# A change to a kernel

A Trainium2 kernel in raw Bass. Each change is traced through the code before it is run; then its result is given, and at the end why.

## The inputs

From the reference program:

~~~python
D_MODEL = 2048
BATCH = 1
SEQ = 512
DEPTH = 1
D_MIX = D_MODEL
HEAD_DIM = 64
RWKV_WIDTH = D_MIX // 2
FOX_WIDTH = D_MIX - RWKV_WIDTH
RWKV_HEADS = RWKV_WIDTH // HEAD_DIM
FOX_HEADS = FOX_WIDTH // HEAD_DIM
DECAY_LORA = max(32, int(round(1.8 * D_MODEL ** 0.5 / 32)) * 32)
ICLR_LORA = max(32, int(round(1.8 * D_MODEL ** 0.5 / 32)) * 32)
GATE_LORA = max(32, int(round(0.6 * D_MODEL ** 0.8 / 32)) * 32)
RWKV_COLS = 3 * RWKV_WIDTH + DECAY_LORA + ICLR_LORA + GATE_LORA
FOX_COLS = 3 * FOX_WIDTH + FOX_HEADS
N_IN = RWKV_COLS + FOX_COLS
D_FF = -(-(8 * D_MODEL) // (3 * 256)) * 256
PLE_DIM = 256
BLOCK_Q = 128
RMS_EPS = 1e-6
GN_EPS = 64e-5
kernel_name = "rwkv7_fox_hybrid_layer"
~~~

The reference program's inputs, by name, type and shape:

~~~text
x: float32 [1, 512, 2048]
p: float32 [1, 1, 512, 256]
attn_norm_g: float32 [1, 2048]
w_in: float32 [1, 2048, 6608]
shift_mu: float32 [1, 3520]
w0: float32 [1, 1024]
w2: float32 [1, 96, 1024]
a0: float32 [1, 1024]
a2: float32 [1, 96, 1024]
g2: float32 [1, 256, 1024]
k_k: float32 [1, 1024]
k_a: float32 [1, 1024]
r_k: float32 [1, 16, 64]
lnx_g: float32 [1, 1024]
lnx_b: float32 [1, 1024]
q_norm_g: float32 [1, 64]
k_norm_g: float32 [1, 64]
fgate_b: float32 [1, 16]
w_out: float32 [1, 2048, 2048]
ffn_norm_g: float32 [1, 2048]
w_gate: float32 [1, 2048, 5632]
w_up: float32 [1, 2048, 5632]
w_down: float32 [1, 5632, 2048]
ple_proj: float32 [1, 256, 2048]
ple_norm_g: float32 [1, 2048]
ple_gate_norm_g: float32 [1, 2048]
ple_gate_w: float32 [1, 2048, 2048]
ple_gate_b: float32 [1, 2048]
~~~

## The kernel

This version passes the check below. Parts that the changes do not touch are left out, as marked.

~~~python
import math
import concourse.bass as bass
from concourse import mybir
F32 = mybir.dt.float32
F32R = mybir.dt.float32r
BF16 = mybir.dt.bfloat16
U32 = mybir.dt.uint32
ALU = mybir.AluOpType
ACT = mybir.ActivationFunctionType
AX = mybir.AxisListType
P = 128
SEQ = 512
D_MODEL = 2048
KT = D_MODEL // P
HALF = KT // 2
TT = SEQ // P
HD = 64
GROUPS = 4
GH = 4
LORA = 96
LORA_SLABS = 4
GROUP_SLABS = 12
IN_SLABS = LORA_SLABS + GROUPS * GROUP_SLABS
OUT_SLABS = D_MODEL // P
D_FF = 5632
CHUNKS = 4
CF = D_FF // P // CHUNKS
DOWN_HALVES = (6, CF - 6)
N_OUT = IN_SLABS
N_FFN = N_OUT + OUT_SLABS
CHUNK_SLABS = 2 * CF + OUT_SLABS
N_PROJ = N_FFN + CHUNKS * CHUNK_SLABS
PROJ_SLABS = 2
PROJ_TILES = 8
N_GATE = N_PROJ + PROJ_SLABS
TILE_GATE = N_PROJ + PROJ_SLABS * PROJ_TILES
CH = 64
SB = 16
LEVELS = 2
NC = SEQ // CH
ROUND_AT, SUBTRACT_AT = ((0, 8), (0, 3)), ((0, 8), (2, 4))
ITEMS_START, ITEM_STEPS = 5, 5
PARTS = {"scores": 0, "exp": 1, "scale": 2, "turn": 7, "values": 9}
GRAM_SLOTS = (1, 3, 5, 7)
SOLVE_SLOT, SOLVE_RATE = 19, 2
X_SLOTS, D_SLOTS = (42, 47), (44, 49)
CHAIN_SLOT, CHAIN_STEP = 52, 5
U_AT, STATE_AT = 2, 3
NORM_X, NORM_FFN, NORM_GATE, NORM_E = 1, 2, 3, 4
DECAY = math.exp(-0.5)
RMS_EPS, GN_EPS = 1e-6, 64e-5
C_ID, C_ONE, C_BLK, C_I64, C_MASK, C_LEVEL = 0, P, 2 * P, 3 * P, 3 * P + CH, 3 * P + 3 * CH
C_I16 = C_LEVEL + 2 * LEVELS * CH
C_COL = C_I16 + SB * SB
PAR = {}
# ... lines 56 to 58 left out
N_PAR = sum(w for _, w in PAR.values())
MU_K, MU_R, MU_V, K_K, K_A, R_K, W0, A0, LN_G, LN_B = range(10)
NG_PAR = 10
def after(eng, sem, value):
    if not (isinstance(value, int) and value <= 0):
        eng.wait_ge(sem, value)
def layer(nc, d):
    sems = {}
    def S(name):
        if name not in sems:
            sems[name] = nc.alloc_semaphore(name)
        return sems[name]
    scratch = {}
    def own_wait(eng, place=1):
        t = scratch[eng.engine]
        if eng.engine == mybir.EngineType.DVE:
            nc.vector.memset(t[:, place:place + 1], 0.0)
        elif eng.engine == mybir.EngineType.Pool:
            nc.gpsimd.tensor_tensor(t[:, place:place + 1], t[:, 0:1], t[:, 0:1], ALU.add)
        else:
            nc.scalar.activation(t[:, 1:2], t[:, 0:1], ACT.Copy)
    f32 = lambda name, shape: nc.dram_tensor(name, shape, F32)
# ... lines 81 to 85 left out
    def sb(name, shape, dt=F32):
        size = math.prod(shape[1:]) * (2 if dt == BF16 else 4)
        t = nc.alloc_sbuf_tensor_at(name, shape, dt, offset=at[0])
        at[0] += (size + 31) // 32 * 32
        assert at[0] <= nc.sbuf_usable_end, (name, at[0], nc.sbuf_usable_end)
        return t
# ... lines 92 to 144 left out
    AR = sb("AR", [P, 2, 2, SEQ])
    B_t = sb("B_t", [P, 2, SEQ])
    K_t = sb("K_t", [P, 2, SEQ])
    bonus = sb("bonus", [P, 2, SEQ])
    v_st = sb("v_st", [P, NC, 2, HD])
# ... lines 150 to 154 left out
    fv_tok = sb("fv_tok", [P, TT, 2 * P])
    small = sb("small", [P, 64])
    o_t = sb("o_t", [P, 2, SEQ])
    overlay = at[0]
    sg_t = sb("sg_t", [P, SEQ])
    a_t = sb("a_t", [P, SEQ])
    d_t = sb("d_t", [P, SEQ])
    pi_t = sb("pi_t", [P, SEQ])
    cf = sb("cf", [P, 2, SEQ])
    at[0] = overlay
    acc_x = sb("acc_x", [P, 2, SEQ])
    at[0] = overlay
    M_t = sb("M_t", [P, NC, 2, 2, 2 * CH])
    after_keys = at[0]
    at[0] = overlay + 4 * 4 * SEQ
    probs_T = [sb("probs_T_even", [P, TT, SEQ])]
    assert at[0] == after_keys
    probs = sb("probs", [P, 2, SEQ])
    probs_T.append(sb("probs_T_odd", [P, TT, SEQ]))
    at[0] = after_keys
    VT_t = sb("VT_t", [P, 4 * NC, CH])
    V_t, T_t = VT_t[:, 0:2 * NC, :], VT_t[:, 2 * NC:4 * NC, :]
    levels_at = at[0] - 4 * 2 * NC * CH
    blocks_at = at[0]
    X_t = sb("X_t", [P, 2 * NC, CH])
# ... lines 180 to 186 left out
    bk_tok = sb("bk_tok", [P, 2, 2, HD])
    R0_t = sb("R0_t", [P, 2, HD])
    U_t = sb("U_t", [P, 2, HD])
    psum = [nc.alloc_psum_tensor(f"bank{i}", [P, SEQ], F32) for i in range(8)]
    aux, b3, b4, b5, b6, b7 = psum[2:]
    def gain_of(name):
        a, w = PAR[name]
        return par[:, a:a + w]
    def const(c, n=P):
        return consts[:, c:c + n]
    def repeated(c, width, count):
        return consts[:, c:c + width].unsqueeze(1).to_broadcast([P, count, width])
    ident = consts[:, C_I64:C_I64 + CH]
    CB_RMS, CB_GN, CB_KK = range(3)
# ... lines 201 to 205 left out
    def load_slab(sp, n, src, cols=(HALF * P, HALF * P), start=0):
        for half in range(2):
            after(sp, lo_ready, 2 * n + half - 1)
            sp.dma_start(raw[:, half, 0:cols[half]], src[:, sum(cols[:half]):sum(cols[:half + 1])]
                         ).then_inc(raw_landed[half], 16)
    def round_slab(act, n, par2, cols=(HALF * P, HALF * P), halves=(0, 1)):
        for half in halves:
            act.wait_ge(raw_landed[half], 16 * (n + 1))
            after(act, weights_used, 2 * n + half - 3)
            nc.scalar.activation(w_hi[:, ring_slots(par2, half), 0:cols[half]], raw[:, half, 0:cols[half]],
                                 ACT.Copy).then_inc(hi_ready, 1)
    def subtract_slab(dve, n, par2, cols=(HALF * P, HALF * P), halves=(0, 1)):
        for half in halves:
            dve.wait_ge(hi_ready, 2 * n + half + 1)
            s = ring_slots(par2, half)
            nc.vector.tensor_tensor(w_lo[:, s, 0:cols[half]], raw[:, half, 0:cols[half]],
                                    w_hi[:, s, 0:cols[half]].bitcast(F32), ALU.subtract).then_inc(lo_ready, 1)
    def three_products(out, s, col, x_hi, x_lo, start, stop, between=()):
        w_h, w_l = w_hi[:, s, col:col + P], w_lo[:, s, col:col + P]
        nc.tensor.matmul(out, w_h, x_hi, start=start, stop=False, skip_group_check=True)
        for _ in between:
            pass
        nc.tensor.matmul(out, w_h, x_lo, start=False, stop=False, skip_group_check=True)
        return nc.tensor.matmul(out, w_l, x_hi, start=False, stop=stop, skip_group_check=True)
# ... lines 230 to 232 left out
        for half in range(2):
# ... lines 234 to 237 left out
                if input_ready is not None:
                    input_ready(kt)
                last = three_products(psum[par2][:], ring_slots(par2, half), k * P, x_hi[:, kt, :], x_lo[:, kt, :],
                                      kt == 0, kt == sum(kts) - 1, burst)
                kt += 1
            last.then_inc(weights_used, 1)
    bank_b = [b3, b4, b5, b6, b7]
    s_bank = [b3, b4]
    pt_bank = [b5, b6]
    hp = lambda j: slice(HD * (j % 2), HD * (j % 2) + HD)
    tok = lambda tt: slice(tt * P, (tt + 1) * P)
    chunk = lambda c: slice(c * CH, (c + 1) * CH)
    def both_heads(out, weights, moving, start, stop, done=None):
        for h in range(2):
            ins = nc.tensor.matmul(out[hp(h)], weights[hp(h)], moving[hp(h)], start=start, stop=stop,
                                   skip_group_check=True)
            if done is not None:
                ins.then_inc(done, 1)
    def pe_rwkv_prep(pe, s, kt, g):
        ft, kind = s // 3, s % 3
        f = 2 * g + ft
        if kind == 0 and kt == 8:
            if ft == 0:
                pe.wait_ge(S("g_weights_landed"), 32 * (g + 1))
                pe.wait_ge(S("tanh_ready"), 1)
                pe.wait_ge(S("xa_ready"), 1)
                if not (isinstance(g, int) and g == 0):
# ... lines 265 to 275 left out
        if kind == 1 and kt == 5:
            pe.wait_ge(S("k_square_ready"), f + 1)
            pe.wait_ge(S("a_ready"), f + 1)
            nc.tensor.matmul(aux[:], const(C_BLK), t1[:], start=True, stop=True).then_inc(S("k_sum_done"), 1)
        if kind == 2 and kt == 4:
            pe.wait_ge(S("rk_ready"), f + 1)
            pe.wait_ge(S("k_sum_ready"), f + 1)
            nc.tensor.matmul(aux[:], const(C_BLK), t1[:], start=True, stop=True).then_inc(S("bonus_done"), 1)
        if s == 3 and kt == 4:
            yield from pe_values(pe, 2 * g)
    def pe_values(pe, f):
        pe.wait_ge(S("v_mixed"), f + 1)
        pe.wait_ge(S("bonus_ready"), f + 1)
        yield
        for c in range(NC):
            both_heads(aux[:, chunk(c)], t2[:, chunk(c)], ident, True, True, S("v_turned") if c == NC - 1 else None)
    def pe_fox_values(pe, g, ft):
        pe.wait_ge(tile_evacuated, LORA_SLABS + GROUP_SLABS * g + GROUP_SLABS - 1 + ft)
        for tt in range(TT):
            last = nc.tensor.transpose(aux[:, tok(tt)], u_t[:, 1 + tt * P:1 + (tt + 1) * P], const(C_ID))
        last.then_inc(S("fox_v_turned"), 1)
    def pe_fox_prep(pe, s, kt, g):
# ... lines 298 to 303 left out
        if c < 4:
# ... lines 305 to 307 left out
            else:
                pe.wait_ge(S("fox_rstd_ready"), 4 * g + c)
            nc.tensor.matmul(aux[:], const(C_BLK), t1[:], start=True, stop=True).then_inc(S("fox_sum_done"), 1)
        else:
            pe.wait_ge(S("fox_rstd_ready"), 4 * g + 4)
# ... lines 313 to 342 left out
    def attention_item(s, kt, part):
        st = KT * s + kt - ITEMS_START - PARTS[part]
        return st // ITEM_STEPS if st % ITEM_STEPS == 0 and 0 <= st < 4 * TT * ITEM_STEPS else None
    def pe_attention(pe, s, kt, gp):
# ... lines 347 to 374 left out
        if q is not None and q % (2 * TT) == 2 * TT - 1:
# ... lines 376 to 380 left out
            if j == 3:
                pe.wait_ge(S("o_ready"), 2 * gp + 1)
            for kb in range(TT):
                for head in (j - 1, j):
                    ins = nc.tensor.matmul(b7[hp(head), kb * P:SEQ], fv_tok[:, kb, head * HD:(head + 1) * HD],
                                           probs_T[head % 2][:, kb, kb * P:SEQ], start=kb == 0, stop=kb == TT - 1,
                                           skip_group_check=True)
                    if kb == TT - 1:
                        ins.then_inc(S("pv_done"), 1)
    slot_of = lambda s, kt: KT * (s - 6) + kt
    gram_bank, level_bank, v_bank, y_bank = (b3, b4, b5, b6), (b3, b4), (b5, b6), (b4, b5)
    halves_of = [range(half * NC, (half + 1) * NC) for half in range(2)]
    all_keys = M_t[:].rearrange("p c f n k -> p (c f) n k")[:, :, 0, 0:CH]
    keys_of = lambda i: all_keys[:, i, :]
    column = lambda i: slice(i % NC * CH, (i % NC + 1) * CH)
    def chain_step(st):
        c, k = (st - CHAIN_SLOT) // CHAIN_STEP, (st - CHAIN_SLOT) % CHAIN_STEP
        return (c, k) if 0 <= c < NC else (None, None)
    def pe_grams(pe, st, g):
        if st not in GRAM_SLOTS:
            return
        p = GRAM_SLOTS.index(st)
        if p == 0:
            pe.wait_ge(S("K_ready"), 2 * g + 2)
            pe.wait_ge(S("R_ready"), 2 * g + 2)
        if p < 2 and not (isinstance(g, int) and g == 0):
            pe.wait_ge(S("probs_ready"), 16 * g)
            pe.wait_ge(S("probs_T_ready"), 16 * g)
        if p >= 2:
            pe.wait_ge(S("M_ready"), NC * g + 2 * p - 2)
        yield
        for c in (2 * p, 2 * p + 1):
            for i, (ft, lhs) in enumerate(((0, B_t), (0, K_t), (1, B_t), (1, K_t))):
                both_heads(gram_bank[c % 4][:, tok(i)], lhs[:, ft, chunk(c)], AR[:, ft, :, chunk(c)], True, True,
                           S("grams_done") if i == 3 else None)
    def pe_levels(pe, st, g):
        if st in X_SLOTS:
            m = X_SLOTS.index(st)
            if m == 0:
                pe.wait_ge(S("solved_landed"), 128 * (g + 1))
            else:
                pe.wait_ge(S("T_ready"), 2 * g + 2)
            yield
            for half in range(2):
                for i in halves_of[half]:
                    both_heads(level_bank[half][:, column(i)], keys_of(i), T_t[:, i, :], True, True,
                               S("X_done") if i % NC == NC - 1 else None)
        if st in D_SLOTS:
            m = D_SLOTS.index(st)
            if m > 0:
                pe.wait_ge(S("V_ready"), 4 * g + 2)
            pe.wait_ge(S("X_ready"), 4 * g + 2 * m + 2)
            yield
            if m == 0:
                for half in range(2):
                    for i in halves_of[half]:
                        both_heads(level_bank[half][:, column(i)], V_t[:, i, :], X_t[:, i, :], True, True,
                                   S("dT_done") if i % NC == NC - 1 else None)
            for half in range(2):
                for i in halves_of[half]:
                    both_heads(v_bank[half][:, column(i)], X_t[:, i, :], V_t[:, i, :], True, True,
                               S("dV_done") if i % NC == NC - 1 else None)
    def pe_chain(pe, st, g):
# ... lines 444 to 447 left out
        entering = state[:, c % 2]
        if k == 0:
            if c == 0:
                pe.wait_ge(S("V_ready"), 4 * g + 4)
                pe.wait_ge(S("v_st_ready"), 2 * g + 2)
                if not (isinstance(g, int) and g == 0):
                    pe.wait_ge(S("o_ready"), 2 * g)
            else:
                pe.wait_ge(S("state_ready"), (NC - 1) * g + c)
            if c >= 2:
                pe.wait_ge(S("Y_ready"), b - 1)
            yield
            for ft in range(2):
                if c > 0:
                    both_heads(b3[:, chunk(ft)], AR[:, ft, 0, chunk(c)], entering[:, ft, :], ft == 0, False)
                both_heads(b3[:, chunk(ft)], M_t[:, c, ft, 1, 0:CH], v_st[:, c, ft, :], c == ft == 0, True,
                           S("R0_done") if ft == 1 else None)
            for i, (lhs, ft) in enumerate(((B_t, 0), (B_t, 1), (K_t, 0), (K_t, 1))):
                if c < NC - 1:
                    both_heads(b7[:, chunk(i)], lhs[:, ft, chunk(c)], ident, True, True,
                               S("bk_turned") if i == 3 else None)
            for ft in range(2):
                if c > 0:
                    both_heads(y_bank[c % 2][:, chunk(ft)], entering[:, ft, :], AR[:, ft, 1, chunk(c)], ft == 0,
                               False)
                both_heads(y_bank[c % 2][:, chunk(ft)], v_st[:, c, ft, :], M_t[:, c, ft, 1, CH:2 * CH],
                           c == ft == 0, False)
        if k == U_AT:
            pe.wait_ge(S("R0_ready"), b + 1)
            yield
            for ft in range(2):
                both_heads(b3[:, chunk(2 + ft)], V_t[:, 2 * c + ft, :], R0_t[:, ft, :], ft == 0, True,
                           S("U_done") if ft == 1 else None)
        if k == STATE_AT:
            pe.wait_ge(S("U_ready"), b + 1)
            if c < NC - 1:
                pe.wait_ge(S("bk_tok_ready"), (NC - 1) * g + c + 1)
            yield
            if c < NC - 1:
                for ft in range(2):
                    both_heads(b6[:, chunk(ft)], bk_tok[:, 0, ft, :], U_t[:, ft, :], ft == 0, False)
                    both_heads(b6[:, chunk(ft)], bk_tok[:, 1, ft, :], v_st[:, c, ft, :], False, True,
                               S("state_step_done") if ft == 1 else None)
            for ft in range(2):
                both_heads(y_bank[c % 2][:, chunk(ft)], U_t[:, ft, :], M_t[:, c, ft, 0, CH:2 * CH], False, True,
                           S("Y_done") if ft == 1 else None)
    def pe_recurrence(pe, s, kt, g):
        yield from pe_grams(pe, slot_of(s, kt), g)
        yield from pe_levels(pe, slot_of(s, kt), g)
        yield from pe_chain(pe, slot_of(s, kt), g)
    def act_rwkv_prep(act, s, kt, g):
        ft, kind = s // 3, s % 3
        f = 2 * g + ft
        gp_col = lambda c: g_par[:, ft, c:c + 1]
        if kind == 0 and kt == 8:
            act.wait_ge(S("z_done"), f + 1)
            act.wait_ge(S("g_par_landed"), 16 * (g + 1))
            nc.scalar.activation(sg_t[:], aux[:], ACT.Sigmoid, bias=gp_col(W0)).then_inc(S("sigmoid_z_ready"), 1)
# ... lines 506 to 526 left out
        if kind == 2 and kt == 5:
            act.wait_ge(S("bonus_done"), f + 1)
            if not (isinstance(g, int) and g == 0):
                act.wait_ge(S("y_plus_bonus"), 2 * g)
            nc.scalar.activation(bonus[:, ft, :], aux[:], ACT.Copy).then_inc(S("bonus_ready"), 1)
        if s == 3 and kt == 5:
            act_values(act, g, 0)
    def act_values(act, g, ft):
        act.wait_ge(S("v_turned"), 2 * (2 * g + ft + 1))
        nc.scalar.activation(v_st[:, :, ft, :], aux[:].rearrange("p (t c) -> p t c", t=NC), ACT.Copy
                             ).then_inc(S("v_st_ready"), 1)
    def act_fox_values(act, gf, ft):
        act.wait_ge(S("fox_v_turned"), gf + 1)
        nc.scalar.activation(fv_tok[:, :, tok(ft)], aux[:].rearrange("p (t c) -> p t c", t=TT), ACT.Copy
                             ).then_inc(S("fox_v_tok_ready"), 1)
# ... lines 542 to 556 left out
    def act_finish(act, s, kt, gp):
# ... lines 558 to 561 left out
        if kt in (2, 3):
            ft = kt - 2
            act.wait_ge(S("y_centered"), 2 * gp + ft + 1)
            nc.scalar.activation((t1, t2)[ft][:], AR[:, ft, 1, :], ACT.Square).then_inc(S("y_squared"), 1)
        if kt == 6:
            for ft in range(2):
# ... lines 568 to 594 left out
    by_chunk = lambda ap: ap.rearrange("p (f c) -> p f c", c=CH)
    def act_recurrence(act, s, kt, g):
        st = slot_of(s, kt)
        c, k = chain_step(st)
        if st in X_SLOTS:
            m = X_SLOTS.index(st)
            for half in range(2):
                act.wait_ge(S("X_done"), 2 * (4 * g + 2 * m + half + 1))
                nc.scalar.activation(X_t[:, half * NC:(half + 1) * NC, :], by_chunk(level_bank[half][:]), ACT.Copy
                                     ).then_inc(S("X_ready"), 1)
        if k == 0:
            act.wait_ge(S("R0_done"), 2 * (NC * g + c + 1))
            nc.scalar.activation(R0_t[:], by_chunk(b3[:, 0:2 * CH]), ACT.Copy).then_inc(S("R0_ready"), 1)
            if c < NC - 1:
                act.wait_ge(S("bk_turned"), 2 * ((NC - 1) * g + c + 1))
                nc.scalar.activation(bk_tok[:].rearrange("p n f c -> p (n f) c"), by_chunk(b7[:, 0:4 * CH]), ACT.Copy
                                     ).then_inc(S("bk_tok_ready"), 1)
        if k == U_AT:
            act.wait_ge(S("U_done"), 2 * (NC * g + c + 1))
            nc.scalar.activation(U_t[:], by_chunk(b3[:, 2 * CH:4 * CH]), ACT.Copy).then_inc(S("U_ready"), 1)
        if k == STATE_AT:
            act.wait_ge(S("Y_done"), 2 * (NC * g + c + 1))
            nc.scalar.activation(AR[:, :, 1, chunk(c)], by_chunk(y_bank[c % 2][:, 0:2 * CH]), ACT.Copy
                                 ).then_inc(S("Y_ready"), 1)
    def evacuate(dve, n, par2):
        dve.wait_ge(weights_used, 2 * n + 2)
        return nc.vector.tensor_tensor(u_t[:, 1:SEQ + 1], psum[par2][:], rstd_x[:], ALU.mult)
    def dve_arrival_rwkv(dve, s, g):
        n = LORA_SLABS + GROUP_SLABS * g + s - 1
        ft, kind = (s - 1) // 3, (s - 1) % 3
# ... lines 625 to 647 left out
        if kind == 1:
# ... lines 649 to 656 left out
            dve.wait_ge(S("rk_ready"), f + 1)
            nc.vector.tensor_tensor(AR[:, ft, 1, :], AR[:, ft, 1, :], d_t[:], ALU.mult).then_inc(S("R_ready"), 1)
        if kind == 2:
            nc.vector.scalar_tensor_tensor(out=t2[:], in0=t1[:], scalar=gp_col(MU_V), in1=u_t[:, 1:SEQ + 1],
# ... lines 661 to 664 left out
    def dve_rwkv_prep(dve, s, kt, g):
        ft, kind = s // 3, s % 3
        f = 2 * g + ft
        gp_col = lambda c: g_par[:, ft, c:c + 1]
        if kind == 0 and kt == 9:
            dve.wait_ge(S("sigmoid_z_ready"), f + 1)
            after(dve, S("R_ready"), f)
            for c in range(NC):
                ins = nc.vector.tensor_tensor_scan(d_t[:, chunk(c)], ones[:, 0:CH], sg_t[:, chunk(c)], 0.0, ALU.mult,
                                                   ALU.add)
            ins.then_inc(S("scan_step"), 1)
            dve.wait_ge(S("scan_step"), 2 * f + 1)
            d3 = d_t[:].rearrange("p (t c) -> p t c", t=NC)
            nc.vector.tensor_copy(mid[:], d3[:, :, CH // 2 - 1]).then_inc(S("scan_step"), 1)
            dve.wait_ge(S("scan_step"), 2 * f + 2)
            nc.vector.tensor_tensor(d3, d3, mid[:].unsqueeze(2).to_broadcast([P, NC, CH]), ALU.subtract
# ... lines 681 to 695 left out
        if kind == 1 and kt == 10:
            dve.wait_ge(S("key_step"), 6 * f + 2)
            nc.vector.tensor_tensor(t1[:], t1[:], a_t[:], ALU.mult).then_inc(S("key_step"), 1)
            dve.wait_ge(S("key_step"), 6 * f + 3)
            nc.vector.tensor_tensor(B_t[:, ft, :], t1[:], pi_t[:], ALU.mult).then_inc(S("key_step"), 1)
        if kind == 1 and kt == 11:
            nc.vector.tensor_scalar(a_t[:], a_t[:], -1.0, gp_col(K_A), ALU.add, ALU.mult
# ... lines 703 to 706 left out
        if kind == 1 and kt == 12:
            dve.wait_ge(S("key_step"), 6 * f + 6)
            nc.vector.tensor_tensor(K_t[:, ft, :], t2[:], pi_t[:], ALU.mult).then_inc(S("K_ready"), 1)
    def dve_arrival_fox(dve, s, g):
        n = LORA_SLABS + GROUP_SLABS * g + s - 1
        c = s - 7
        if c >= 1:
            if c <= 4:
                dve.wait_ge(S("fox_qk_ready"), 4 * g + c)
        if c == 5:
            dve.wait_ge(S("fox_v_turned"), 2 * g + 1)
        evacuate(dve, n, (s - 1) % 2).then_inc(tile_evacuated, 1)
    def dve_fox_prep(dve, s, kt, g):
        c = s - 7
        if 0 <= c < 4 and kt == 6:
            dve.wait_ge(S("fox_rstd_ready"), 4 * g + c + 1)
            dst, gain = (q_aug, qg8) if c < 2 else (k_aug, gain_of("k_g"))
            for hh in range(2):
                ps = slice(HD * hh, HD * hh + HD)
                ins = nc.vector.scalar_tensor_tensor(out=dst[0:HD, 2 * (c % 2) + hh, :], in0=u_t[ps, 1:SEQ + 1],
                                                     scalar=gain[ps, :], in1=t2[ps, :], op0=ALU.mult, op1=ALU.mult)
            ins.then_inc(S("fox_qk_ready"), 1)
    def dve_finish(dve, s, kt, gp):
        if s != 0:
# ... lines 731 to 754 left out
    def dve_attention(dve, s, kt, gp):
# ... lines 756 to 766 left out
        if q is not None and q % (2 * TT) == 2 * TT - 1:
            j = q // TT
            dve.wait_ge(S("pv_done"), 4 * gp + j + 1)
            if j == 1:
                dve.wait_ge(S("o_stored"), 32 * gp + 1)
            nc.vector.tensor_copy(o_t[:, j // 2, :], b7[:]).then_inc(S("o_ready"), 1)
    LN_SLOT = 9
    def level_mask(m, lower):
        return repeated(C_LEVEL + (2 * m + lower) * CH, CH, NC).bitcast(U32)
    def dve_recurrence(dve, s, kt, g):
        st = slot_of(s, kt)
        if st == LN_SLOT:
            nc.vector.tensor_copy(ln_par[:], g_par[:, :, LN_G:LN_B + 1]).then_inc(S("ln_kept"), 1)
        for c in range(NC):
            if st == GRAM_SLOTS[c // 2] + c % 2:
                dve.wait_ge(S("grams_done"), 2 * (NC * g + c + 1))
                dve.wait_ge(S("M_cleared"), NC * g + c + 1)
                own_wait(dve, 1 + c % 4)
                nc.vector.copy_predicated(M_t[:, c].rearrange("p f n c -> p (f n) c"),
                                          repeated(C_MASK, 2 * CH, 4).bitcast(U32),
                                          gram_bank[c % 4][:].rearrange("p (n c) -> p n c", n=4)
                                          ).then_inc(S("M_ready"), 1)
        half_of = lambda t, half: t[:, half * NC:(half + 1) * NC, :]
        last_step = SOLVE_RATE * (st - SOLVE_SLOT + 1)
        for j in range(max(1, last_step - SOLVE_RATE + 1), min(last_step, SB - 2) + 1):
            n = SB - 1 - j
            outer = outer_t[:, 0:j * n].rearrange("p (r c) -> p r c", c=n)
            if j == 1:
                dve.wait_ge(S("blocks_landed"), 16 * (g + 1))
            else:
                dve.wait_ge(S("solve_step"), 28 * g + 2 * j - 2)
            nc.vector.tensor_tensor(outer, block_t[:, 0:j, j:j + 1].to_broadcast([P, j, n]),
                                    block_t[:, j:j + 1, j + 1:SB].to_broadcast([P, j, n]), ALU.mult
# ... lines 800 to 809 left out
        if st in D_SLOTS:
            m = D_SLOTS.index(st)
            for half in range(2):
                if m == 0:
                    dve.wait_ge(S("dT_done"), 2 * (2 * g + half + 1))
                    own_wait(dve, 1 + half)
                    nc.vector.copy_predicated(half_of(T_t, half), level_mask(m, 1), by_chunk(level_bank[half][:])
                                              ).then_inc(S("T_ready"), 1)
            for half in range(2):
                dve.wait_ge(S("dV_done"), 2 * (4 * g + 2 * m + half + 1))
                own_wait(dve, 3 + half)
                nc.vector.copy_predicated(half_of(V_t, half), level_mask(m, 0), by_chunk(v_bank[half][:])
                                          ).then_inc(S("V_ready"), 1)
        c, k = chain_step(st)
        if k == STATE_AT and c < NC - 1:
            dve.wait_ge(S("state_step_done"), 2 * ((NC - 1) * g + c + 1))
            if c > 0:
                dve.wait_ge(S("carried_ready"), (NC - 2) * g + c)
            for ft in range(2):
# ... lines 829 to 831 left out
                else:
                    ins = nc.vector.scalar_tensor_tensor(out=state[:, (c + 1) % 2, ft, :], in0=b6[:, chunk(ft)],
                                                         scalar=scale, in1=carried[:, ft, :], op0=ALU.mult,
                                                         op1=ALU.add)
            ins.then_inc(S("state_ready"), 1)
    def pool_rwkv_prep(pool, s, kt, g):
        if s % 3 == 0 and kt == 11:
            pool.wait_ge(S("d_ready"), 2 * g + s // 3 + 1)
            nc.gpsimd.tensor_tensor(sg_t[:], d_t[:], sg_t[:], ALU.subtract).then_inc(S("d_prev_ready"), 1)
    def pool_attention(pool, s, kt, gp):
        q = attention_item(s, kt, "scale")
        if q is not None:
            n = (q % TT + 1) * P
            pool.wait_ge(S("rsum_ready"), 16 * gp + q + 1)
            own_wait(pool, 1 + q % 2)
            nc.gpsimd.tensor_scalar(probs[:, q % 2, 0:n], probs[:, q % 2, 0:n], small[:, 12 + q % 2:13 + q % 2],
                                    1.0, ALU.mult, ALU.mult).then_inc(S("probs_normed"), 1)
    def pool_clear(pool, c, g):
        if c == 0:
            pool.wait_ge(S("K_ready"), 2 * g + 2)
            pool.wait_ge(S("R_ready"), 2 * g + 2)
            own_wait(pool, 4)
        if c == NC // 2:
            pool.wait_ge(S("c_stored"), 32)
            if not (isinstance(g, int) and g == 0):
                pool.wait_ge(S("pv_done"), 4 * g)
            own_wait(pool, 5)
        nc.gpsimd.memset(M_t[:, c], 0.0).then_inc(S("M_cleared"), 1)
    def pool_recurrence(pool, s, kt, g):
        st = slot_of(s, kt)
        if st < NC // 2:
            pool_clear(pool, NC // 2 + st, g)
        if st in (4, 5):
            nc.gpsimd.memset((V_t, T_t)[st - 4], 0.0).then_inc(S("blocks_cleared"), 1)
        c, k = chain_step(st)
        if k == 0 and 0 < c < NC - 1:
            pool.wait_ge(S("state_ready"), (NC - 1) * g + c)
            own_wait(pool, 3)
            for ft in range(2):
                ins = nc.gpsimd.tensor_scalar(carried[:, ft, :], state[:, c % 2, ft, :], st_scale[:, ft, c:c + 1],
                                              1.0, ALU.mult, ALU.mult)
            ins.then_inc(S("carried_ready"), 1)
    def dve_arrival_lora(dve, m):
        if m == 0:
# ... lines 876 to 910 left out
    def act_arrival_lora(act, m):
        if m == 0:
            act.wait_ge(S("lora_mixed"), 1)
            nc.scalar.activation(tanh_w[0:LORA, :], t2[0:LORA, :], ACT.Tanh).then_inc(S("tanh_ready"), 1)
            fs = slice(LORA, LORA + 16)
            act.wait_ge(S("forget_step"), 2)
            nc.scalar.activation(cf[fs, 1, :], cf[fs, 1, :], ACT.Exp, scale=-1.0).then_inc(S("forget_log_step"), 1)
            act.wait_ge(S("forget_log_step"), 1)
            nc.scalar.activation(cf[fs, 1, :], cf[fs, 1, :], ACT.Ln, bias=1.0).then_inc(S("forget_log_step"), 1)
        if m >= 2:
            act.wait_ge(S("lora_mixed"), m)
            nc.scalar.activation(sig_g[:, m - 2, :], t2[:], ACT.Sigmoid).then_inc(S("sig_g_ready"), 1)
    def pool_arrival_lora(pool, m):
        pool.wait_ge(tile_evacuated, m + 1)
        nc.gpsimd.tensor_tensor(t1[:], u_t[:, 0:SEQ], u_t[:, 1:SEQ + 1], ALU.subtract).then_inc(S("shift_ready"), 1)
    def hn_steps(gain):
        def on_act(act, o, tile, idx, norm):
            act.wait_ge(tile_evacuated, tile + 1)
            nc.scalar.activation(hn_hi[:, o, :], h_t[:, o, :], ACT.Copy, scale=gain_of(gain)[:, o_col(o)]
                                 ).then_inc(S("hn_hi_ready"), 1)
            act.wait_ge(S("h_summed"), idx + norm)
            own_wait(act)
            nc.scalar.activation(sq_s[:], h_t[:, o, :], ACT.Square).then_inc(S("h_squared"), 1)
        def on_dve(dve, o, idx):
            dve.wait_ge(S("hn_hi_ready"), idx + 1)
            nc.vector.scalar_tensor_tensor(out=hn_lo[:, o, :], in0=h_t[:, o, :], scalar=gain_of(gain)[:, o_col(o)],
                                           in1=hn_hi[:, o, :].bitcast(F32), op0=ALU.mult, op1=ALU.subtract
                                           ).then_inc(S("hn_ready"), 1)
        def on_pool(pool, idx):
            pool.wait_ge(S("h_squared"), idx + 1)
            nc.gpsimd.tensor_tensor(acc_h[:], acc_h[:], sq_s[:], ALU.add).then_inc(S("h_summed"), 1)
        return on_act, on_dve, on_pool
    def o_col(o):
        return slice(o, o + 1) if isinstance(o, int) else bass.ds(o, 1)
# ... lines 945 to 947 left out
    def pairs(eng, count, body):
        with eng.Fori(0, count - 1) as i:
            body(i, False)
        body(count - 1, True)
    def group_loop(eng, group):
        group(0, None)
        with eng.Fori(0, GROUPS - 1) as i:
            group(i + 1, i)
    TAIL_TILES = [*range(6), *range(8, 14), 6, 7, 14, 15]
# ... lines 957 to 960 left out
    def tail_source(kt):
        if kt in (6, 7):
            return AR[:, kt - 6, 1, :]
        return o_t[:, kt - fox_tiles, :] if kt >= fox_tiles else in_lo[:, kt, :].bitcast(F32)
    def tail_steps(each):
        for st in range(6 * KT + 1):
            each(st, st // KT, st % KT)
# ... lines 968 to 970 left out
    with nc.Block() as block:
        @block.sync
        def _(sp):
# ... lines 974 to 985 left out
            def load_params(g):
                sp.dma_start(g_par[:], d["g_params"][g]).then_inc(S("g_par_landed"), 16)
            def load_lora(g):
                for i, w in enumerate(("w2", "a2")):
                    sp.dma_start(w2a2[0:LORA, i, :], d[w][g]).then_inc(S("g_weights_landed"), 16)
# ... lines 991 to 1003 left out
            def store_rwkv(gp):
                sp.wait_ge(S("y_rwkv_ready"), 2 * gp + 2)
                for ft in range(2):
                    sp.dma_start(y_dram[2 * gp + ft], AR[:, ft, 1, :]).then_inc(S("y_rwkv_stored"), 16)
            def store_fox(gp):
                sp.wait_ge(S("o_ready"), 2 * gp + 2)
                for pr in range(2):
                    sp.dma_start(y_dram[2 * GROUPS + 2 * gp + pr], o_t[:, pr, :]).then_inc(S("o_stored"), 16)
            def take_blocks(g):
                sp.wait_ge(S("M_ready"), NC * g + NC)
                for hb in range(P // SB):
                    rows, cols = slice(SB * hb, SB * hb + SB), slice(SB * hb % CH, SB * hb % CH + SB)
                    sp.dma_start(blocks_dram[hb].rearrange("i r c -> r i c"), all_keys[rows, :, cols]
                                 ).then_inc(S("blocks_stored"), 16)
                sp.wait_ge(S("blocks_stored"), 128 * (g + 1))
                sp.dma_start(block_t[:], blocks_dram.rearrange("b i r c -> (b i) r c")).then_inc(S("blocks_landed"), 16)
            def return_blocks(g):
                sp.wait_ge(S("blocks_solved"), 2 * g + 2)
                sp.wait_ge(S("blocks_cleared"), 2 * g + 2)
                for which in range(2):
                    sp.dma_start(solved_dram[:, which].rearrange("b i r c -> b i (r c)"),
                                 solved[:, which].rearrange("p r c -> p (r c)")).then_inc(S("solved_stored"), 16)
                sp.wait_ge(S("solved_stored"), 32 * (g + 1))
                for hb in range(P // SB):
                    rows, cols = slice(SB * hb, SB * hb + SB), slice(SB * hb % CH, SB * hb % CH + SB)
                    sp.dma_start(VT_t[rows, :, cols], solved_dram[hb].rearrange("w i r c -> r (w i) c")
                                 ).then_inc(S("solved_landed"), 16)
# ... lines 1031 to 1086 left out
        def _(pe):
# ... lines 1088 to 1099 left out
            def group(g, gp):
                for s in range(GROUP_SLABS):
                    def side(kt):
                        if s < 6:
                            if gp is not None:
                                pe_attention(pe, s, kt, gp)
                                pe_finish(pe, s, kt, gp)
                            yield from pe_rwkv_prep(pe, s, kt, g)
                        else:
                            yield from pe_fox_prep(pe, s, kt, g)
                            yield from pe_recurrence(pe, s, kt, g)
                    multiply_slab(pe, slab_of(g, s), s % 2, in_hi, in_lo, side=side)
# ... lines 1112 to 1138 left out
            def gate_up_pair(c, i, first):
                for j in range(2):
                    def side(kt):
                        if first and j == 0:
                            pe.wait_ge(S("hn_ready"), kt + 1)
                        if first and j == 0 and kt == 15:
                            pe.wait_ge(S("h_summed"), KT + 1)
                            nc.tensor.matmul(aux[:], ones[:], acc_h[:], start=True, stop=True,
                                             skip_group_check=True).then_inc(S("norm_summed"), 1)
                    multiply_slab(pe, ffn_base(c) + 2 * i + j, j, hn_hi, hn_lo, side=side)
            def down(c):
                with pe.Fori(0, OUT_SLABS // 2) as i:
                    for j in range(2):
                        def side(kt):
                            if j == 0 and kt == 0:
                                pe.wait_ge(S("low_part_ready"), 2 + CF * c + DOWN_HALVES[0])
                            if j == 0 and kt == DOWN_HALVES[0]:
                                pe.wait_ge(S("low_part_ready"), 2 + CF * c + CF)
                        multiply_slab(pe, down_base(c) + 2 * i + j, j, act_hi, act_lo, kts=DOWN_HALVES, side=side)
# ... lines 1158 to 1166 left out
            for u in range(PROJ_SLABS):
# ... lines 1168 to 1176 left out
                if u == 0:
                    pe.wait_ge(S("h_summed"), 2 * KT + 2)
                    pe.wait_ge(S("norm_ready"), NORM_FFN)
                    nc.tensor.matmul(aux[:], ones[:], acc_h[:], start=True, stop=True).then_inc(S("norm_summed"), 1)
            def gate_slab(o, j, first):
                def side(kt):
                    if first and kt == 15:
                        pe.wait_ge(S("e_summed"), KT)
                        pe.wait_ge(S("norm_ready"), NORM_GATE)
                        nc.tensor.matmul(aux[:], ones[:], acc_e[:], start=True, stop=True,
                                         skip_group_check=True).then_inc(S("norm_summed"), 1)
                after(pe, tile_evacuated, TILE_GATE + o - 1)
                multiply_slab(pe, N_GATE + o, j, hn_hi, hn_lo, side=side)
# ... lines 1190 to 1196 left out
        def _(act):
# ... lines 1198 to 1211 left out
            def rstd(dst, norm):
                act.wait_ge(S("norm_summed"), norm)
                nc.scalar.activation(dst[:], aux[:], ACT.Ln, scale=1.0 / D_MODEL, bias=cb(CB_RMS)
                                     ).then_inc(S("norm_logged"), 1)
                act.wait_ge(S("norm_logged"), norm)
                nc.scalar.activation(dst[:], dst[:], ACT.Exp, scale=-0.5).then_inc(S("norm_ready"), 1)
# ... lines 1218 to 1239 left out
            def tail(st, s, kt):
# ... lines 1241 to 1244 left out
                if st in cut_at:
# ... lines 1246 to 1252 left out
                        act.wait_ge(S("o_ready"), 2 * (GROUPS - 1) + k - fox_tiles + 1)
                    if i == 0:
                        act.wait_ge(weights_used, 2 * N_OUT)
                    nc.scalar.activation(in_hi[:, k, :], tail_source(k), ACT.Copy).then_inc(S("in_hi_ready"), 1)
            tail_steps(tail)
            def out_pair(i, last):
                for j in range(2):
                    n = N_OUT + 2 * i + j
                    round_slab(act, n + 2, j)
                    ffn_norm[0](act, 2 * i + j, n, 2 * i + j, 1)
            pairs(act, OUT_SLABS // 2, out_pair)
            rstd(rstd_h, NORM_FFN)
            def gate_up_pair(c, i, last):
                for j in range(2):
                    n = ffn_base(c) + 2 * i + j
                    round_slab(act, n + 2, j, down_cols if last else gate_slab_cols)
                    t = CF * c + i
                    if j == 0:
                        act.wait_ge(tile_evacuated, n + 1)
                        nc.scalar.activation(silu_s[:], gate_s[:], ACT.Silu).then_inc(S("silu_ready"), 1)
                    else:
                        act.wait_ge(S("act_product_ready"), t + 1)
                        nc.scalar.activation(act_hi[:, i, :], up_s[:], ACT.Copy).then_inc(S("act_hi_ready"), 1)
            def down_pair(c, i, last, final):
                for j in range(2):
                    n = down_base(c) + 2 * i + j
                    round_slab(act, n + 2, j, gate_slab_cols if last else down_cols)
                    if final:
                        gate_norm[0](act, 2 * i + j, n, KT + 2 * i + j, 2)
            act.wait_ge(S("p_landed"), 16)
            for k in range(2):
                nc.scalar.activation(p_hi[:, k, :], p_raw[:, k, :], ACT.Copy).then_inc(S("p_hi_ready"), 1)
            with act.Fori(0, CHUNKS - 1) as c:
                pairs(act, CF, lambda i, last: gate_up_pair(c, i, last))
# ... lines 1287 to 1298 left out
            def gate_slot(o, j, last):
                if not last:
                    round_slab(act, N_GATE + o + 2, j)
                if isinstance(o, int) and o == 0:
                    rstd(rstd_e, NORM_E)
                act.wait_ge(tile_evacuated, TILE_GATE + o + 1)
                nc.scalar.activation(silu_s[:], gate_s[:], ACT.Sigmoid, bias=gain_of("gate_b")[:, o_col(o)]
                                     ).then_inc(S("gate_ready"), 1)
# ... lines 1307 to 1342 left out
            def cut_next_slab(s, kt, g):
                if kt in SUBTRACT_AT[s < 6]:
                    subtract_slab(dve, slab_of(g, s) + 1, (s + 1) % 2, halves=(SUBTRACT_AT[s < 6].index(kt),))
# ... lines 1346 to 1369 left out
            def tail(st, s, kt):
                dve_attention(dve, s, kt, GROUPS - 1)
                dve_finish(dve, s, kt, GROUPS - 1)
                if st in (2, 4):
                    subtract_slab(dve, N_OUT + 1, 1, halves=(st // 2 - 1,))
                if st in cut_at:
                    i = cut_at[st]
                    k = TAIL_TILES[i]
                    dve.wait_ge(S("in_hi_ready"), KT + i + 1)
                    nc.vector.tensor_tensor(in_lo[:, k, :], tail_source(k), in_hi[:, k, :].bitcast(F32), ALU.subtract
                                            ).then_inc(S("in_ready"), 1)
            tail_steps(tail)
            def add_to_residual(o, n, j):
                dve.wait_ge(weights_used, 2 * n + 2)
                nc.vector.tensor_tensor(h_t[:, o, :], h_t[:, o, :], psum[j][:], ALU.add).then_inc(tile_evacuated, 1)
            def out_pair(i, last):
                for j in range(2):
                    o, n = 2 * i + j, N_OUT + 2 * i + j
                    subtract_slab(dve, n + 2, j, halves=(0,))
                    add_to_residual(o, n, j)
                    subtract_slab(dve, n + 2, j, halves=(1,))
                    ffn_norm[1](dve, o, o)
# ... lines 1392 to 1419 left out
            def down_pair(c, i, last, final):
                for j in range(2):
                    o, n = 2 * i + j, down_base(c) + 2 * i + j
                    next_cols = gate_slab_cols if last else down_cols
                    subtract_slab(dve, n + 2, j, next_cols, halves=(0,))
                    add_to_residual(o, n, j)
                    subtract_slab(dve, n + 2, j, next_cols, halves=(1,))
                    if final:
                        gate_norm[1](dve, o, KT + o)
# ... lines 1429 to 1473 left out
        def _(pool):
            nc.gpsimd.memset(scratch[mybir.EngineType.Pool][:], 0.0)
            nc.gpsimd.memset(acc_x[:, 1, :], 0.0).then_inc(S("sums_cleared"), 1)
            pool.wait_ge(S("sums_cleared"), 1)
            for i in range(KT // 2):
# ... lines 1479 to 1484 left out
            pool.wait_ge(S("x_summed_pool"), KT // 2)
            nc.gpsimd.memset(u_t[:, 0:1], 0.0).then_inc(S("u_column_cleared"), 1)
            pool.wait_ge(S("u_column_cleared"), 1)
            for i, t in enumerate((q_aug, k_aug)):
                after(pool, S("aug_ones_ready"), i)
                nc.gpsimd.memset(t[HD:HD + 2, :, :], 1.0).then_inc(S("aug_ones_ready"), 1)
            pool.wait_ge(S("aug_ones_ready"), 2)
            pool.wait_ge(S("consts_landed"), 32)
# ... lines 1493 to 1514 left out
            def sum_squares(first):
                with pool.Fori(0, KT) as o:
                    ffn_norm[2](pool, first + o)
# ... lines 1518 to 1532 left out
def tiles(w):
    k, n = w.shape
    return w.reshape(k // P, P, n // P, P).transpose(2, 1, 0, 3).reshape(n // P, P, k)
def columns(v):
    return v.reshape(-1, P).T
def kernel(x, p, attn_norm_g, w_in, shift_mu, w0, w2, a0, a2, g2, k_k, k_a, r_k, lnx_g, lnx_b, q_norm_g,
# ... lines 1539 to 1543 left out
    A = lambda v: np.asarray(v)[0]
    wi, mu = A(w_in), A(shift_mu)
    RW = 1024
# ... lines 1547 to 1553 left out
        for ft in range(2):
# ... lines 1555 to 1604 left out
    d = {k: nc.dram_tensor(k, v.shape, mybir.dt.from_np(v.dtype), kind="ExternalInput").ap()
         for k, v in arrays.items()}
    d["out"] = nc.dram_tensor("out", [KT, P, SEQ], F32, kind="ExternalOutput").ap()
# ... lines 1608 to 1611 left out
~~~

## The check

Each version is built for the chip and then run in the instruction-level simulator with its race detector on. The run must end, and the outputs must be finite and agree with the reference within bounds. A version can fail by a data race, a semaphore race, a deadlock, NaN or inf, wrong values, a read of memory that it has not written, or a refusal by the build. The simulator fills memory that was never written with NaN and refuses most reads of bytes that still belong to an earlier tile. The race detector takes semaphore waits and drains, with what follows from them, as order. Queue order serves between TensorE's matmuls and transposes, except in the row-tile case below; on another engine it does not order a compute instruction's write after an earlier compute instruction's read, whatever the distance. It also counts as data races, when nothing orders them, two engines on one PSUM bank and 32-partition quadrant, reads included; two matmuls from different row tiles of one tiling mode into one bank and quadrant; and two Pool instructions in which different Q7 cores both read or both write the same 16 partitions, the cores being counted from each operand's start partition. A wait on an engine's compute instruction covers its earlier compute instructions. Most reads of SBUF or PSUM bytes last written under another tensor's name are refused, padding included.

## Change 1, to the kernel above

~~~diff
--- before.py
+++ after.py
@@ -164,7 +164,7 @@
     at[0] = overlay
     acc_x = sb("acc_x", [P, 2, SEQ])
     at[0] = overlay
-    M_t = sb("M_t", [P, NC, 2, 2, 2 * CH])
+    M_t = sb("M_t", [P, 2, NC, 2, 2 * CH])
     after_keys = at[0]
     at[0] = overlay + 4 * 4 * SEQ
     probs_T = [sb("probs_T_even", [P, TT, SEQ])]
@@ -247,9 +247,9 @@
     hp = lambda j: slice(HD * (j % 2), HD * (j % 2) + HD)
     tok = lambda tt: slice(tt * P, (tt + 1) * P)
     chunk = lambda c: slice(c * CH, (c + 1) * CH)
-    def both_heads(out, weights, moving, start, stop, done=None):
+    def both_heads(out, weights, moving, start, stop, done=None, cross=False):
         for h in range(2):
-            ins = nc.tensor.matmul(out[hp(h)], weights[hp(h)], moving[hp(h)], start=start, stop=stop,
+            ins = nc.tensor.matmul(out[hp(h + cross)], weights[hp(h)], moving[hp(h)], start=start, stop=stop,
                                    skip_group_check=True)
             if done is not None:
                 ins.then_inc(done, 1)
@@ -390,7 +390,7 @@
     slot_of = lambda s, kt: KT * (s - 6) + kt
     gram_bank, level_bank, v_bank, y_bank = (b3, b4, b5, b6), (b3, b4), (b5, b6), (b4, b5)
     halves_of = [range(half * NC, (half + 1) * NC) for half in range(2)]
-    all_keys = M_t[:].rearrange("p c f n k -> p (c f) n k")[:, :, 0, 0:CH]
+    all_keys = M_t[:, 0].rearrange("p c f k -> p (c f) k")[:, :, 0:CH]
     keys_of = lambda i: all_keys[:, i, :]
     column = lambda i: slice(i % NC * CH, (i % NC + 1) * CH)
     def chain_step(st):
@@ -410,9 +410,11 @@
             pe.wait_ge(S("M_ready"), NC * g + 2 * p - 2)
         yield
         for c in (2 * p, 2 * p + 1):
-            for i, (ft, lhs) in enumerate(((0, B_t), (0, K_t), (1, B_t), (1, K_t))):
-                both_heads(gram_bank[c % 4][:, tok(i)], lhs[:, ft, chunk(c)], AR[:, ft, :, chunk(c)], True, True,
-                           S("grams_done") if i == 3 else None)
+            for ft in range(2):
+                for n, lhs in enumerate((B_t, K_t)):
+                    both_heads(gram_bank[p % 2 * 2 + n][:, tok(c % 2 * 2 + ft)], lhs[:, ft, chunk(c)],
+                               AR[:, ft, :, chunk(c)], True, True, S("grams_done") if c % 2 == ft == 1 else None,
+                               cross=n == 0)
     def pe_levels(pe, st, g):
         if st in X_SLOTS:
             m = X_SLOTS.index(st)
@@ -457,40 +459,44 @@
             if c >= 2:
                 pe.wait_ge(S("Y_ready"), b - 1)
             yield
+            y = y_bank[c % 2]
             for ft in range(2):
                 if c > 0:
-                    both_heads(b3[:, chunk(ft)], AR[:, ft, 0, chunk(c)], entering[:, ft, :], ft == 0, False)
-                both_heads(b3[:, chunk(ft)], M_t[:, c, ft, 1, 0:CH], v_st[:, c, ft, :], c == ft == 0, True,
-                           S("R0_done") if ft == 1 else None)
-            for i, (lhs, ft) in enumerate(((B_t, 0), (B_t, 1), (K_t, 0), (K_t, 1))):
+                    both_heads(b3[:, chunk(ft)], AR[:, ft, 0, chunk(c)], entering[:, ft, :], ft == 0, False, cross=True)
                 if c < NC - 1:
-                    both_heads(b7[:, chunk(i)], lhs[:, ft, chunk(c)], ident, True, True,
-                               S("bk_turned") if i == 3 else None)
+                    both_heads(b7[:, chunk(ft)], K_t[:, ft, chunk(c)], ident, True, True,
+                               S("bk_turned") if ft == 1 else None)
             for ft in range(2):
+                both_heads(b3[:, chunk(ft)], M_t[:, 1, c, ft, 0:CH], v_st[:, c, ft, :], c == ft == 0, True,
+                           S("R0_done") if ft == 1 else None, cross=True)
                 if c > 0:
-                    both_heads(y_bank[c % 2][:, chunk(ft)], entering[:, ft, :], AR[:, ft, 1, chunk(c)], ft == 0,
-                               False)
-                both_heads(y_bank[c % 2][:, chunk(ft)], v_st[:, c, ft, :], M_t[:, c, ft, 1, CH:2 * CH],
-                           c == ft == 0, False)
+                    both_heads(y[:, chunk(ft)], entering[:, ft, :], AR[:, ft, 1, chunk(c)], ft == 0, False)
+            for ft in range(2):
+                if c < NC - 1:
+                    both_heads(b6[:, chunk(2 + ft)], B_t[:, ft, chunk(c)], ident, True, True,
+                               S("bk_turned") if ft == 1 else None, cross=True)
+                both_heads(y[:, chunk(ft)], v_st[:, c, ft, :], M_t[:, 1, c, ft, CH:2 * CH], c == ft == 0, False)
         if k == U_AT:
             pe.wait_ge(S("R0_ready"), b + 1)
+            if c < NC - 1:
+                pe.wait_ge(S("bk_tok_ready"), (NC - 1) * g + c + 1)
             yield
+            for ft in range(2):
+                if c < NC - 1:
+                    both_heads(b6[:, chunk(ft)], bk_tok[:, 1, ft, :], v_st[:, c, ft, :], ft == 0, False)
             for ft in range(2):
                 both_heads(b3[:, chunk(2 + ft)], V_t[:, 2 * c + ft, :], R0_t[:, ft, :], ft == 0, True,
                            S("U_done") if ft == 1 else None)
         if k == STATE_AT:
             pe.wait_ge(S("U_ready"), b + 1)
-            if c < NC - 1:
-                pe.wait_ge(S("bk_tok_ready"), (NC - 1) * g + c + 1)
             yield
-            if c < NC - 1:
-                for ft in range(2):
-                    both_heads(b6[:, chunk(ft)], bk_tok[:, 0, ft, :], U_t[:, ft, :], ft == 0, False)
-                    both_heads(b6[:, chunk(ft)], bk_tok[:, 1, ft, :], v_st[:, c, ft, :], False, True,
-                               S("state_step_done") if ft == 1 else None)
             for ft in range(2):
-                both_heads(y_bank[c % 2][:, chunk(ft)], U_t[:, ft, :], M_t[:, c, ft, 0, CH:2 * CH], False, True,
-                           S("Y_done") if ft == 1 else None)
+                if c < NC - 1:
+                    both_heads(b6[:, chunk(ft)], bk_tok[:, 0, ft, :], U_t[:, ft, :], False, True,
+                               S("state_step_done") if ft == 1 else None, cross=True)
+            for ft in range(2):
+                both_heads(y_bank[c % 2][:, chunk(ft)], U_t[:, ft, :], M_t[:, 0, c, ft, CH:2 * CH], False, True,
+                           S("Y_done") if ft == 1 else None, cross=True)
     def pe_recurrence(pe, s, kt, g):
         yield from pe_grams(pe, slot_of(s, kt), g)
         yield from pe_levels(pe, slot_of(s, kt), g)
@@ -606,8 +612,9 @@
             act.wait_ge(S("R0_done"), 2 * (NC * g + c + 1))
             nc.scalar.activation(R0_t[:], by_chunk(b3[:, 0:2 * CH]), ACT.Copy).then_inc(S("R0_ready"), 1)
             if c < NC - 1:
-                act.wait_ge(S("bk_turned"), 2 * ((NC - 1) * g + c + 1))
-                nc.scalar.activation(bk_tok[:].rearrange("p n f c -> p (n f) c"), by_chunk(b7[:, 0:4 * CH]), ACT.Copy
+                act.wait_ge(S("bk_turned"), 4 * ((NC - 1) * g + c + 1))
+                nc.scalar.activation(bk_tok[:, 1], by_chunk(b7[:, 0:2 * CH]), ACT.Copy)
+                nc.scalar.activation(bk_tok[:, 0], by_chunk(b6[:, 2 * CH:4 * CH]), ACT.Copy
                                      ).then_inc(S("bk_tok_ready"), 1)
         if k == U_AT:
             act.wait_ge(S("U_done"), 2 * (NC * g + c + 1))
@@ -777,14 +784,15 @@
         st = slot_of(s, kt)
         if st == LN_SLOT:
             nc.vector.tensor_copy(ln_par[:], g_par[:, :, LN_G:LN_B + 1]).then_inc(S("ln_kept"), 1)
-        for c in range(NC):
-            if st == GRAM_SLOTS[c // 2] + c % 2:
-                dve.wait_ge(S("grams_done"), 2 * (NC * g + c + 1))
-                dve.wait_ge(S("M_cleared"), NC * g + c + 1)
-                own_wait(dve, 1 + c % 4)
-                nc.vector.copy_predicated(M_t[:, c].rearrange("p f n c -> p (f n) c"),
+        for i in range(NC):
+            p, n = i // 2, i % 2
+            if st == GRAM_SLOTS[p] + n:
+                dve.wait_ge(S("grams_done"), 2 * (NC * g + i + 1))
+                dve.wait_ge(S("M_cleared"), NC * g + 2 * p + 2)
+                own_wait(dve, 1 + i % 4)
+                nc.vector.copy_predicated(M_t[:, n, 2 * p:2 * p + 2].rearrange("p c f k -> p (c f) k"),
                                           repeated(C_MASK, 2 * CH, 4).bitcast(U32),
-                                          gram_bank[c % 4][:].rearrange("p (n c) -> p n c", n=4)
+                                          gram_bank[i % 4][:].rearrange("p (n c) -> p n c", n=4)
                                           ).then_inc(S("M_ready"), 1)
         half_of = lambda t, half: t[:, half * NC:(half + 1) * NC, :]
         last_step = SOLVE_RATE * (st - SOLVE_SLOT + 1)
@@ -856,7 +864,7 @@
             if not (isinstance(g, int) and g == 0):
                 pool.wait_ge(S("pv_done"), 4 * g)
             own_wait(pool, 5)
-        nc.gpsimd.memset(M_t[:, c], 0.0).then_inc(S("M_cleared"), 1)
+        nc.gpsimd.memset(M_t[:, :, c].rearrange("p n f k -> p n (f k)"), 0.0).then_inc(S("M_cleared"), 1)
     def pool_recurrence(pool, s, kt, g):
         st = slot_of(s, kt)
         if st < NC // 2:
~~~

### Trace

1. The diff, hunk by hunk.
 - `M_t`: axes go from [chunk, ft, n, 2·CH] to [n, chunk, ft, 2·CH]; 16 KiB per partition as before.
 - `both_heads`: `cross=True` sends head h's product to the other 64 output partitions.
 - `all_keys`: now plane n=0 of `M_t`.
 - `pe_grams`: B products, crossed, go to b3/b5 and K products to b4/b6; a pair p fills two banks; `grams_done` placement moves.
 - `pe_chain`: b3, b4/b5, b6, b7 regrouped; B transposes move to b6 columns 128–255; `bk_turned` doubles; the `bk_tok_ready` wait moves to `U_AT`.
 - `act_recurrence`: two copies into `bk_tok`, from b7 and b6, wait of 4 per chunk.
 - `dve_recurrence`: predicated copies per plane and pair, `M_cleared` wait changed.
 - `pool_clear`: the memset covers both planes of chunk c.

2. Head bookkeeping. Do the crossed products meet partners on the same partitions? B keys land swapped, so `all_keys`, T, X and V are swapped. R0 is written with `cross=True` from unswapped `AR`/`entering` and from `M_t[:, 1]`/`v_st`, so it is swapped. U = V·R0 uncrossed stays swapped. `bk_tok[:, 0]` comes from a crossed transpose, so `bk_tok[:, 0]`×U with `cross=True` returns to normal order, as does U×`M_t[:, 0]`. The K Grams and the K transposes are never crossed. The `take_blocks`/`return_blocks` rows are the same rows both ways. Consistent.

3. Gram counts. `S("grams_done") if c % 2 == ft == 1` fires for odd c, ft=1: two heads for B, then two for K, so 4 per pair. DVE at i=0 waits 2 (B bank b3 complete), at i=1 waits 4 (b4). A middle trip, i=5 (p=2, n=1), waits 12 = 4·3. The last, i=7, waits 16. The bank filled by pair p is b3/b4 for even p and b5/b6 for odd; p=2 waits `M_ready` 2, exactly pair 0's two copies, and p=3 waits 4. While DVE reads b3 for B, the remaining PE writes of that pair are K into b4. Shape: `tok(c % 2 * 2 + ft)` gives order (c, f), matching `"p c f k -> p (c f) k"`. No fault.

4. Row tiles. Crossing means a quadrant may now receive row tile 0 or row tile 1. Do both meet in one bank unordered?
 - b3: R0 all crossed, U uncrossed after `R0_ready`; the next R0 follows `state_ready`, which follows `state_step_done` on PE, later than U.
 - b6: crossed B transposes, then uncrossed `bk_tok[:, 1]`×`v_st` after `bk_tok_ready`, then crossed `bk_tok[:, 0]`×U after `U_ready`. The `U_done` matmuls stand after the uncrossed ones in PE order, so that wait covers them.
 - y bank: uncrossed at k=0, crossed after `U_ready`.
 - Gram banks: b3/b5 always crossed, b4/b6 never; the X matmuls of slot 42 follow `solved_landed`, hence `M_ready`.
 All separated by a semaphore.

5. Accumulate bits. As the Trainium skill's PSUM page has it, `first_mm` clears a whole bank over the written quadrants and later matmuls overwrite clear columns. b6: the transposes start, ACT reads columns 128–255, then ft=0 starts again and clears; ft=1 without start overwrites; the crossed terms add to set bits. R0 in b3, and y: one start at ft=0, then overwrite, then add. For c=0 the first `M_t[:, 1]` product starts. Correct.

6. `bk_turned`: K gives 2, B gives 2 per chunk; `4 * ((NC - 1) * g + c + 1)` is 4 at first, 28 at c=6 of g=0. `bk_tok_ready` sits on the second copy, and a wait on it covers the first. c=7 has no transposes and no wait. The next chunk's b6 transposes follow `state_ready`, after DVE's b6 read. Closed.

7. Placement of `M_t`. Its base is `overlay`. In the same bytes: `sg_t` 0–2 KiB, `a_t` 2–4, `d_t` 4–6, `pi_t` 6–8, `cf` 8–12; and `probs_T_even` begins at `overlay + 4 * 4 * SEQ` = 8 KiB and runs to 16 KiB. Before the diff a chunk was 512 words, 2 KiB: chunks 0–3 lay in 0–8 KiB, chunks 4–7 in 8–16 KiB. Now plane n is 8·2·128 words = 8 KiB and chunk c holds c to c+1 KiB and 8+c to 9+c KiB. So chunk 0 already reaches 8–9 KiB, the first words of `cf` and of `probs_T_even`.

8. Do the clear's waits still cover those bytes? `pool_clear` at c=0 waits `K_ready` and `R_ready` of 2g+2, which free `sg_t`…`pi_t`. Only at `c == NC // 2` does it wait `c_stored` 32 and, for g>0, `pv_done` 4g. The memset `M_t[:, :, c]` for c = 0…3 now writes 8–12 KiB before those waits. `pool_recurrence` clears 4–7 at slots 0–3, so chunks 0–3 are cleared earlier, at a call in unprinted lines, and DVE's first Gram copy needs `M_cleared` of 2.

9. Could `R_ready` imply `pv_done` for g≥1? Second-half `R_ready` comes in `dve_arrival_rwkv` at s=5, kind 1 of the slab before. The last values item is q=15: 16·s+kt = 75+5+9 = 89, so s=5, kt=9. `pv_done` 4g is therefore reached after that `R_ready` in the slab schedule. PE reads `probs_T[head % 2][:, kb, kb * P:SEQ]` there, at kb=0 from the very start of `probs_T_even`. On Pool itself the last attention step is the scale of q=15 (step 82), which waits `rsum_ready` and precedes the transposes and pv. None of it orders the memset after those PE reads.

10. For g=0 the same memset covers `cf` before `c_stored`; SP may give an order there through its weight loads, in lines not printed. The g≥1 conflict does not depend on that. Pool's own group loop is unprinted too, so a wait there cannot be excluded, but the explicit `pv_done` wait at c=4 suggests none comes earlier.

11. Other uses of `M_t`: the memset's `"p n f k -> p n (f k)"` merges stride 128 and is legal; `M_cleared` 2p+2 reaches 8 at most and slots 0–3 precede the pair needing it. No further fault.

12. Ranking. The head swap, banks and counts hold. The remaining fault is the clearing of chunks 0–3, whose n=1 half overlies `probs_T_even` (and `cf`) while its waits were left at chunk 4. Were the memset really early, a PE read of bytes renamed to `M_t` would be refused, or values would change; but the missing order exists on every schedule. The forecast is a data race between Pool's memset and accesses to the overlaid tensors.

Verdict before the run: it fails with a data race (chance of passing: 10 in 100).

### Result

The version failed with a data race.

~~~text
RaceCondition: Single-core race (core 0)
READ(probs_T_even_113) without proper synchronization with prior op WRITE(M_t_112) which is Pool instruction #90, but this READ is only synchronized with Pool instructions through #88.
Prior Instruction I-9315 :  PL Memset out=[dt.float32@M_t_112_set:[[4096, 128], [2048, 2], [1, 256]]] mode=Const constant=0  update:S[M_cleared]++1
Current Instruction I-2887 :  PE Matmult wait:S[o_ready]>=R[PE_tmp_2316] out=[dt.float32@bank7_set:[[512, 64], [1, 512]]] in=[dt.float32@probs_T_even_113_set:[[2048, 128], [1, 512]], dt.float32@fv_tok_103_set+128:[[1024, 128], [1, 64]]] start_tensor_calc=True stop_tensor_calc=False tile_size=(128, 64) tile_position=(0, 0) 
~~~

## Trying a fix

Steps 8 and 9 found this. The write, Pool #90, is a memset of `M_t` covering both planes; the PE read, waiting on `o_ready`, is the j=3 product from `probs_T_even`. The `c_stored` and `pv_done` waits must stand before chunk 0's clear.

~~~diff
--- before.py
+++ after.py
@@ -859,10 +859,8 @@
             pool.wait_ge(S("K_ready"), 2 * g + 2)
             pool.wait_ge(S("R_ready"), 2 * g + 2)
-            own_wait(pool, 4)
-        if c == NC // 2:
             pool.wait_ge(S("c_stored"), 32)
             if not (isinstance(g, int) and g == 0):
                 pool.wait_ge(S("pv_done"), 4 * g)
-            own_wait(pool, 5)
+            own_wait(pool, 4)
         nc.gpsimd.memset(M_t[:, :, c].rearrange("p n f k -> p n (f k)"), 0.0).then_inc(S("M_cleared"), 1)
     def pool_recurrence(pool, s, kt, g):
~~~

Every clear now follows both waits, so planes at 8 to 12 KiB are free of `cf` and `probs_T_even`. The new risk is a deadlock, if Pool still owes the attention a step when it blocks. PE being synchronized through #88, with `own_wait` as #89, makes #88 likely the scale of q=15, already behind Pool. The unprinted place of SP's `c_stored` transfers keeps some doubt. Chance of passing: 83 in 100.

The patched version passed the check.

The pass bears out the cause and shows that the earlier waits bring no deadlock; the patched version was not run on a chip. It cures the fault and keeps the whole change. For g≥1, chunks 0–3 now clear only after the last value products of the group before. "Every clear now follows both waits" is false for g=0, where `pv_done` is skipped. That #88 is the scale of q=15 rests on left-out lines and stays a guess.

## Why change 1 failed

Two engines' accesses to the same bytes, one of them a write, need an order that follows from semaphore waits or drains; the check and the message give that rule. In the passing kernel chunks 0–3 stayed below 8 KiB, and the waits at chunk 4 covered the rest. A chip could be harmed: the Trainium skill's overview calls such unsynced access a real hazard, and here zeros can replace live probabilities (not run).

The trace in hindsight. The forecast was right. Steps 7 to 9 decided it, and they hold. Steps 8 to 10 rested partly on left-out lines: the early `pool_clear` calls, Pool's group loop, and the slot of the value products, taken from the "values" offset. The message settles the doubt of step 10 that a wait there "cannot be excluded": the memset, Pool #90, is the prior operation and ran before the read, and the read is ordered with Pool only through #88. Whether the `cf` overlap for g=0 was also a race stays unsettled; the patched version waits for `c_stored` before its first clear, so it does not depend on the answer.

To carry over. When a buffer that shares bytes with other tensors has its axes reordered, recompute the byte range of each clear or write and check that the wait guarding each overlaid tensor still precedes the first write that reaches it.
